# A change to a kernel

A Trainium2 kernel in raw Bass. Each change is traced through the code before it is run; then its result is given, and at the end why.

## The inputs

From the reference program:

~~~python
D_MODEL = 1024
BATCH = 1
SEQ = 512
DEPTH = 2
DEC_BATCH = 8
DEC_SEQ = 16
PAST_LEN = 256
CHUNK = 64
Q_BLOCK = 128
N_A = DEPTH // 2
N_B = DEPTH - N_A
SB_HEADS = 16
SB_HEAD_DIM = D_MODEL // SB_HEADS
SB_WIDTH = SB_HEADS * SB_HEAD_DIM
DA_HEADS = 8
DA_HEAD_DIM = D_MODEL // (2 * DA_HEADS)
DA_V_DIM = 2 * DA_HEAD_DIM
DA_WIDTH = DA_HEADS * DA_V_DIM
DA_QK_WIDTH = DA_HEADS * 2 * DA_HEAD_DIM
ROT_DIM = DA_HEAD_DIM // 4
ROPE_THETA = 500000.0
NORM_EPS = 1e-6
MASK_VALUE = -1e30
kernel_name = "yoco_stickbreak_diffattn_stream_step"
_drawn_inputs = setup_inputs
def setup_inputs(seed: int = 0) -> dict:
    key = jax.random.key(seed)
    ks = jax.random.split(key, 32)
    f32 = jnp.float32
    D = D_MODEL
    sd = D ** -0.5
    def nrm(k, shape, s=1.0):
        return jax.random.normal(k, shape, f32) * s
    def gain(k, shape):
        return 1.0 + 0.05 * jax.random.normal(k, shape, f32)
    return {
        "x_prompt": nrm(ks[0], (BATCH, SEQ, D)),
        "x_sample": nrm(ks[1], (DEC_BATCH, DEC_SEQ, D)),
        "c_prompt": nrm(ks[2], (BATCH, D)),
        "c_sample": nrm(ks[3], (DEC_BATCH, D)),
        "cache_a_k": nrm(ks[4], (N_A, DEC_BATCH, PAST_LEN, SB_HEADS, SB_HEAD_DIM)),
        "cache_a_v": nrm(ks[5], (N_A, DEC_BATCH, PAST_LEN, SB_HEADS, SB_HEAD_DIM)),
        "cache_b_k": nrm(ks[6], (DEC_BATCH, PAST_LEN, DA_HEADS, 2, DA_HEAD_DIM)),
        "cache_b_v": nrm(ks[7], (DEC_BATCH, PAST_LEN, DA_HEADS, DA_V_DIM)),
        "ln_pre_a": gain(ks[8], (N_A, D)),
        "ln_post_a": gain(ks[9], (N_A, D)),
        "mod_w_a": nrm(ks[10], (N_A, D, 3 * D), sd),
        "mod_b_a": nrm(ks[11], (N_A, 3 * D), 0.02),
        "w_in_a": nrm(ks[12], (N_A, D, 4 * SB_WIDTH), sd),
        "w_out_a": nrm(ks[13], (N_A, SB_WIDTH, D), SB_WIDTH ** -0.5),
        "ln_kv": gain(ks[14], (D,)),
        "mod_w_kv": nrm(ks[15], (D, 2 * D), sd),
        "mod_b_kv": nrm(ks[16], (2 * D,), 0.02),
        "w_kv_b": nrm(ks[17], (D, DA_QK_WIDTH + DA_WIDTH), sd),
        "ln_pre_b": gain(ks[18], (N_B, D)),
        "ln_post_b": gain(ks[19], (N_B, D)),
        "mod_w_b": nrm(ks[20], (N_B, D, 3 * D), sd),
        "mod_b_b": nrm(ks[21], (N_B, 3 * D), 0.02),
        "w_in_b": nrm(ks[22], (N_B, D, DA_QK_WIDTH + DA_WIDTH), sd),
        "w_out_b": nrm(ks[23], (N_B, DA_WIDTH, D), DA_WIDTH ** -0.5),
        "lambda_q1": nrm(ks[24], (N_B, DA_HEAD_DIM), 0.1),
        "lambda_k1": nrm(ks[25], (N_B, DA_HEAD_DIM), 0.1),
        "lambda_q2": nrm(ks[26], (N_B, DA_HEAD_DIM), 0.1),
        "lambda_k2": nrm(ks[27], (N_B, DA_HEAD_DIM), 0.1),
        "subln_b": gain(ks[28], (N_B, DA_V_DIM)),
    }
def setup_inputs(seed=0):
    import zlib
    import numpy as np
    out = dict(_drawn_inputs(seed))
    spreads = {}
    factors = {'mod_b_kv': 2.701, 'lambda_q1': 5.746, 'lambda_k1': 8.0}
    for name, (base, spread) in spreads.items():
        noise = np.random.default_rng([zlib.crc32(name.encode()), seed]).standard_normal(out[name].shape)
        drawn = base * np.exp(spread * noise) if base else spread * noise
        out[name] = __import__('jax').numpy.asarray(drawn.astype(out[name].dtype))
    for name, factor in factors.items():
        out[name] = (out[name] * factor).astype(out[name].dtype)
    return out
~~~

## The kernel

This version passes the check below. Parts that the changes do not touch are left out, as marked.

~~~python
import math
from contextlib import ExitStack
import numpy as np
import concourse.bass as bass
from concourse import mybir
from concourse.alu_op_type import AluOpType as ALU
F32 = mybir.dt.float32
BF16 = mybir.dt.bfloat16
F32R = mybir.dt.float32r
ACT = mybir.ActivationFunctionType
AX = mybir.AxisListType
P = 128
D = 1024
KT = D // P
SEQ = 512
NT = SEQ // P
NSEQ = 8
NEW = 16
TT = NT + 1
TOK = TT * P
PAST = 256
PK = PAST // P
KEYS = PAST + NEW
# ... lines 24 to 26 left out
ROWS = 1 + NSEQ
SCALE = HD ** -0.5
EPS = 1e-6
# ... lines 30 to 40 left out
def constant_table():
# ... lines 42 to 52 left out
    for i in range(TT):
        pos = (P * i + p) if i < NT else PAST + p % NEW
# ... lines 55 to 68 left out
def build(nc, i, o):
    ctx = ExitStack()
    with ctx:
# ... lines 72 to 83 left out
        X, RA, RB, RC, RD, KN = (region(20) for _ in range(6))
# ... lines 85 to 100 left out
        G = [sb(f"gate_{l}", [P, 2, D]) for l in "ab"]
# ... lines 102 to 113 left out
        ysq = sb("ysq", [P, 2, TT])
        yvar = sb("yvar", [P, 3, TT])
# ... lines 116 to 120 left out
        PIECES = [(0, 1), (1, 2), (2, 4), (4, 6), (6, 8)]
        NF = len(PIECES)
# ... lines 123 to 134 left out
        xh2, hkv32, hb32 = tok(RC), feat(RD), feat(RB)
# ... lines 136 to 153 left out
        vnewb = [qbT[:, 2 * b:2 * b + 2, 0:SEQ] for b in range(2)]
# ... lines 155 to 160 left out
        osq = qbT[:, 4:6, 0:SEQ]
        ps = [ctx.enter_context(nc.psum_tensor(f"bank{b}", [P, NC], F32)) for b in range(8)]
# ... lines 163 to 192 left out
                  ("yb", wob, 0), ("yb", wob, 1)]
        SL = 4
# ... lines 195 to 202 stand in the diff
                    count[e] += 1
                    freed[ci, t].append((e, count[e]))
        mods = [("a", i["mod_w_a"][0], c) for c in range(6)] + [("kv", i["mod_w_kv"], c) for c in range(4)] \
            + [("b", i["mod_w_b"][0], c) for c in range(6)]
        order = [0] * NF + [4, 5, 14, 15, 6, 7, 8, 9, 10, 11, 12, 13]
        tasks, task_end = [], []
        for pos, m in enumerate(order):
            if mods[m][2] >= 4:
                tasks += [(pos, 0), (pos, 1)]
            elif pos < NF or (pos - NF) % 2 == 0:
                tasks.append((pos, 0))
            task_end.append(len(tasks))
        def sum_of(pos):
            return pos if pos < NF else NF + (pos - NF) // 2
        def mod_bank(n):
            return ps[7] if n >= NF else ps[5]
        def tasks_of(ci):
            return [n for n, (pos, _) in enumerate(tasks) if pos in (NF + 2 * ci, NF + 2 * ci + 1)]
        BATCHES = SL * YA
        batches_at = {divmod(h, 2): (2 * e, 2 * e + 1) for e, h in enumerate((7, 10, 14, 17, 20, 23, 27, 30, 33, 36, 40, 43))}
# ... lines 223 to 225 left out
        for ci in range(YA):
            end = event_slots[2 * ci + 1]
            summed_at[end] = ci
            if ci == YA - 1:
                task_at.update({(end + 1, kk): n for kk, n in enumerate(tasks_of(ci))})
                continue
# ... lines 232 to 248 left out
        s_whi, s_wlo, s_wu = sem("w_high"), sem("w_low"), sem("w_slot_used")
        s_mu, s_macc, s_msum, s_mout, s_mdone = (sem(n) for n in (
            "mod_slot_used", "mod_first_summed", "mod_partial_read", "mod_out", "mod_read"))
# ... lines 252 to 258 stand in the diff
        s_stored = {n: sem("stored_" + n) for n in ("ak", "av", "bk", "bv")}
        s_rot = sem("rotated")
        s_yv, s_ysr, s_yr, s_x2, s_xr, s_xs, s_skv = (sem(n) for n in (
            "y_variance", "y_sqrt", "y_rstd", "x_updated", "x_back", "x_spilled", "samples_kv"))
# ... lines 263 to 265 left out
        s_ghi, s_glo, s_g, s_gr = ([sem(f"g_{n}_{l}") for l in "ab"] for n in ("w_high", "w_low", "projected", "read"))
# ... lines 267 to 282 left out
        def wait_slot_used(eng, n):
            ci, s = divmod(n, SL)
            if s == SL - 1:
                eng.wait_ge(s_pj, TT * (ci + 1))
            else:
                eng.wait_ge(s_wu, (SL - 1) * ci + s + 1)
        def wait_read(eng, ci, t):
            for e, v_ in freed[ci, t]:
                eng.wait_ge({"act": s_pjA, "dve": s_pjV}[e], v_)
        def wait_chunk_read(eng, ci):
# ... lines 293 to 299 stand in the diff
            OPENING += [("p", PIECES[q][0]), ("q", q), ("p", PIECES[q][0] + 1)]
        def piece_of(k):
            return next(q for q, (k0, k1) in enumerate(PIECES) if k0 <= k < k1)
        STAGES = [("xa", OPENING, (6, 7)), ("qa", ALL, (6,)), ("ka", ALL, (6,)),
                  ("xb", MIXED, (5, 6, 7)), ("kb", ALL, (5, 6, 7)),
                  ("q1b", HALVES[0], (5, 6, 7)), ("q2b", HALVES[1], (4, 5, 6, 7)),
                  ("og", ALL[2:] + ALL[:2], (7, 6, 5))]
        tr_of, uses = {}, []
        for st, groups, banks in STAGES:
            tr_of[st] = []
            for g, grp in enumerate(groups):
                engines = ["dve"] if (st == "xb" and grp[0] == "s") or st == "og" or grp[0] == "q" else ["act"] if st == "xa" \
                    else ["act", "dve"] if st == "xb" else [("act", "dve")[g % 2]]
                tr_of[st].append((len(uses), grp))
                uses.append((engines, banks[g % len(banks)]))
        def tr_done(n, e):
            return sum(e in u for u, _ in uses[:n + 1])
        def wait_tr_read(eng, n):
            for e in uses[n][0]:
                eng.wait_ge({"act": s_trA, "dve": s_trV}[e], tr_done(n, e))
        def wait_group_read(eng, st, grp):
            wait_tr_read(eng, next(n for n, g in tr_of[st] if g == grp))
        def wait_stage_read(eng, st):
            n = tr_of[st][-1][0]
# ... lines 324 to 326 left out
        def tr_dst(dst, grp):
            kind, k = grp
            return dst[:, k, 0:SEQ] if kind == "p" else dst[:, 4 * k:4 * k + 4, SEQ:TOK]
        def tr_bank(n, grp):
            b = ps[uses[n][1]]
            if grp[0] == "q":
                a = PIECES[grp[1]][1] - PIECES[grp[1]][0]
                return b[:, 0:a * P].rearrange("p (a n) -> p a n", a=a)
            return b[:, :] if grp[0] == "p" else b[:, :].rearrange("p (a n) -> p a n", a=4)
        beside = {}
        start_steps = {(1, 1): [("first", 2)], (1, 3): [("second", 2)], (1, 4): [("turn", 4), ("turn", 5)],
# ... lines 338 to 344 stand in the diff
        for idx in range(len(ALL)):
            for stage, ci in (("qa", A0 + 2), ("ka", A0 + 4)):
                beside.setdefault((ci, idx + 1) if idx < 7 else (ci + 1, idx - 6), []).append((stage, idx))
            beside.setdefault((YB - 2, idx // 2), []).append(("kb", idx))
        for idx in range(len(HALVES[0])):
            beside.setdefault((YB - 1, idx + 3), []).append(("q1b", idx))
        H_BASE = {"xa": 0, "ya": KT, "kv": 2 * KT, "b": 3 * KT, "yb": 4 * KT}
        h_src = {"xa": h32a, "ya": feat(RB), "kv": hkv32, "b": hb32, "yb": gT[1]}
        def split_ready(eng, name, k):
# ... lines 354 to 356 left out
            elif name == "kv":
                n = next(n for n, g in tr_of["xb"] if g == ("p", k))
# ... lines 359 to 363 left out
                wait_slot_used(eng, SL * 11 + k // 2)
            else:
# ... lines 366 to 373 stand in the diff
        turned = [("k", 0, c) for c in range(4)]
        for s in range(NSEQ):
# ... lines 376 to 379 left out
        def bank_a(use):
            return ps[(0, 1, 7)[turned.index(use) % 3]]
        def bank_b(use):
            return ps[(0, 1, 7)[turned_b.index(use) % 3]]
        block = ctx.enter_context(nc.Block())
        @block.sync
        def _(sp):
            sp.dma_start(cin, i["cT"]).then_inc(s_c, 16)
            sp.dma_start(const[:, 0:C_EXP], i["consts"][:, 0:C_EXP]).then_inc(s_const, 16)
            def load_first(q):
                k0, k1 = PIECES[q]
                for a in range(2):
                    w = P * (k1 - k0)
                    sp.dma_start(first[q][:, :, w * a:w * (a + 1)],
                                 i["mod_w_a"][0].rearrange("(k p) n -> p k n", p=P)[:, :, D * a + P * k0:D * a + P * k1])\
# ... lines 395 to 401 left out
            def load_batch(m):
# ... lines 403 to 409 left out
                _, w, c = mods[order[NF + 2 * ci]]
# ... lines 411 to 434 left out
            for l, (bias, ln) in enumerate(((i["mod_b_a"], i["ln_post_a"]), (i["mod_b_b"], i["ln_post_b"]))):
                sp.dma_start(gvec[l][0], bias[0, 2 * D:3 * D].partition_broadcast(P)).then_inc(s_gb, 16)
# ... lines 437 to 444 left out
            def gates(l, slots, between):
                def one(p):
                    sp.dma_start(wraw[p % 2].rearrange("p (k n) -> p k n", k=KT), gcols[l][:, :, P * p:P * (p + 1)])\
# ... lines 448 to 474 left out
            gates(0, SL * YA, early_a)
            sp.wait_ge(s_glo[0], HEAD + PAIRS)
            load(SL * YA)
            load(SL * YA + 1)
# ... lines 479 to 492 left out
            sp.dma_start(x[:, 0:NT, :], i["x_prompt"].rearrange("b (t p) n -> p (b t) n", p=P)).then_inc(s_xr, 16)
# ... lines 494 to 501 stand in the diff
            def load_kb(s, b):
                sp.wait_ge(d_kt, s * 4 + (HEAD - 4))
# ... lines 504 to 516 left out
            gates(1, SL * YB, early_b)
# ... lines 518 to 522 left out
            for s in range(2, NSEQ - 1):
                load_kb(s + 1, (s + 1) % 2)
                load_vb(s, s % 2)
                if s == NSEQ - 2:
                    sp.wait_ge(d_kt, HEAD + 4 * (NSEQ - 1))
                    load(SL * YB)
                    load(SL * YB + 1)
# ... lines 530 to 533 left out
            load(SL * YB + 2)
            load(SL * YB + 3)
            sp.wait_ge(s_tr, tr_of["og"][-1][0] + 1)
            sp.dma_start(x[:, :, :], x_scratch).then_inc(s_xr, 16)
            for n in range(SL * YB + 4, SL * len(chunks)):
                load(n)
            for t in range(TT):
                sp.wait_ge(s_x2, TT + t + 1)
# ... lines 542 to 545 left out
        def _(pool):
# ... lines 547 to 557 left out
            def stage_new(s, b, kt_src, q_src, kt_dst, q_dst, done, z_done):
                pool.wait_ge(z_done, s * 2 + HEAD)
                new = bass.ds(s * NEW + SEQ, NEW)
                copies = [(kt_dst[b][:, :, PAST:KEYS], kt_src[:, :, new]), (q_dst[0:HD, :, 0:NEW], q_src[0:HD, :, new]),
                          (q_dst[HD:P, :, NEW:32], q_src[HD:P, :, new])]
                for n, (dst, src) in enumerate(copies):
                    nc.gpsimd.tensor_copy(dst, src).then_inc(done, 1)
# ... lines 565 to 575 left out
            pool.wait_ge(s_tr, tr_of["kb"][-1][0] + 1)
# ... lines 577 to 594 left out
        def _(act):
# ... lines 596 to 603 left out
            def x_square(stage, dst, t):
                nc.scalar.activation(dst[:, t, :], x[:, t, :], ACT.Square,
                                     accum_out=ss[:, TT * stage + t:TT * stage + t + 1]).then_inc(s_ss, 1)
            def x_root(a, n):
# ... lines 608 to 615 stand in the diff
                if n >= SL * len(chunks):
                    return
                act.wait_ge(s_w[n % 2], 16 * (n // 2 + 1))
                if n >= 2:
                    wait_slot_used(act, n - 2)
                nc.scalar.activation(whl[:, n % 2, 0, :], wraw[n % 2], ACT.Copy).then_inc(s_whi, 1)
            def h_high(name, k):
                split_ready(act, name, k)
# ... lines 624 to 652 stand in the diff
                    if c == 1:
                        return y_end(int(ci >= YB))
# ... lines 655 to 657 left out
                for t in range(TT):
                    for e, v_ in freed[ci, t]:
                        if e == "act":
                            act.wait_ge(s_pj, TT * ci + t + 1)
                            nc.scalar.activation(dst_of[kind][:, t, NC * (c % 2):NC * (c % 2 + 1)], ps[t][:, :],
                                                 ACT.Copy).then_inc(s_pjA, 1)
            def read_group(stage, idx, dst):
                n, grp = tr_of[stage][idx]
                if "act" in uses[n][0]:
                    act.wait_ge(s_tr, n + 1)
                    nc.scalar.activation(tr_dst(dst, grp), tr_bank(n, grp), ACT.Copy).then_inc(s_trA, 1)
# ... lines 669 to 672 left out
            def stream(c0, c1, split=1, ahead=0, gates=None):
                for n in range(SL * c0, SL * c1):
                    if SL * c0 + split <= n + 1 < SL * c1 + ahead:
                        w_high(n + 1)
                    for stage, idx in beside_slot(n):
                        read_group(stage, idx, tr_out[stage])
                    if gates is not None and n == SL * c1 - 1:
                        wait_slot_used(act, n - 1)
                        g_high(gates, 0, 0)
                    if n % SL == SL - 1:
                        read(n // SL)
                    if n // SL == 11:
                        for k in range(2 * (n % SL), 2 * (n % SL) + 2):
                            h_high("b", k)
            def affine(dst, k, bank, vs):
                nc.scalar.activation(dst, bank, ACT.Identity, bias=modT[:, vs, k, 0:1], scale=modT[:, vs + 1, k, 0:1])\
                    .then_inc(s_trA, 1)
            act.wait_ge(s_const, 16)
            nc.scalar.activation(small[:, 5:6], const[:, C_ID:C_ID + 1], ACT.Sqrt)
            for pos, t in enumerate(X_ORDER):
                act.wait_ge(s_x[t], 16)
                x_square(0, xh, t)
                x_root(t, pos + 1)
            w_high(0)
            for n, (kind, k) in tr_of["xa"]:
                if kind == "p":
                    act.wait_ge(s_mdone, piece_of(k) + 1)
                    act.wait_ge(s_tr, n + 1)
                    affine(h32a[:, k, 0:SEQ], k, tr_bank(n, (kind, k)), 0)
                    h_high("xa", k)
                    if k % 2 and k < KT - 1:
                        w_high(k // 2 + 1)
            nc.scalar.activation(small[:, 5:6], const[:, C_ID:C_ID + 1], ACT.Sigmoid)
# ... lines 706 to 718 stand in the diff
                nc.scalar.activation(gT[l][:, p, 320 * half:320 * (half + 1)], ps[7][:, 0:320], ACT.Copy).then_inc(s_gr[l], 1)
            act.wait_ge(s_mdone, task_end[NF + 3])
# ... lines 721 to 790 left out
            w_high(SL * YA)
            sample_a(NSEQ - 1, 1, False, silus=(0, 1))
            h_high("ya", 0)
            w_high(SL * YA + 1)
            for k in range(2, KT):
                silu(0, k)
                h_high("ya", k - 1)
            h_high("ya", KT - 1)
            stream(YA, B0, split=2)
            modulate(hkv32)
# ... lines 801 to 807 stand in the diff
                act.wait_ge(b_nb, p * NT + (HEAD + u + 1))
                act.wait_ge(b_t, p * NT + (HEAD + u - 1))
                for c in range(2):
                    nc.scalar.activation(pr[:, u % 2, c, 0:w], ps[2 * (u % 2) + c][:, 0:w], ACT.Exp,
                                         bias=small[:, 16 + 4 * u + c:17 + 4 * u + c], scale=SCALE,
# ... lines 813 to 847 left out
            def exps_s(s):
                for g in range(2):
                    act.wait_ge(d_nb, s * 2 + (HEAD + g + 1))
                    act.wait_ge(d_wt, s + HEAD)
                    nc.scalar.activation(spr[:, g, :], ps[2 + g][:, 0:KEYS], ACT.Exp, bias=small[:, 18 + g:19 + g],
# ... lines 853 to 882 left out
            def head_root(columns, n):
                act.wait_ge(s_ov, n)
                nc.scalar.activation(osum[:, columns], osum[:, columns], ACT.Sqrt).then_inc(s_osr, 1)
# ... lines 886 to 913 left out
        def _(dve):
# ... lines 915 to 923 left out
            nc.vector.memset(epsilon[:, :], EPS).then_inc(s_cz, 1)
            def inverse_root(a, pos=None):
                dve.wait_ge(s_sqrt, (a if pos is None else pos) + 1)
                nc.vector.reciprocal(rstd[:, a:a + 1], ss[:, a:a + 1]).then_inc(s_rstd, 1)
            def normed(stage, dst, t, done, pos=None):
                a = TT * stage + t
                dve.wait_ge(s_rstd, (a if pos is None else pos) + 1)
                nc.vector.tensor_scalar(dst[:, t, :], x[:, t, :], rstd[:, a:a + 1], None, ALU.mult).then_inc(done, 1)
            def read_partial(m):
                if m >= 2:
                    dve.wait_ge(s_mout, task_end[max(pos for pos in range(len(order)) if sum_of(pos) == m - 2)])
# ... lines 935 to 946 left out
            def finish_task(n):
                pos, r = tasks[n]
                group, _, c = mods[order[pos]]
                dve.wait_ge(s_mout, n + 1)
                if pos < NF:
                    k, w = slice(*PIECES[pos]), PIECES[pos][1] - PIECES[pos][0]
# ... lines 953 to 955 left out
                    link(nc.vector.tensor_tensor(scale, sc, b1, ALU.add))
                    link(nc.vector.tensor_scalar(scale, scale, 1.0, None, ALU.add))
                    link(nc.vector.tensor_tensor(scale, scale, ln, ALU.mult))
                    nc.vector.tensor_tensor(modT[:, 0, k, :], sh, b0, ALU.add).then_inc(s_mdone, 1)
                elif c < 4:
                    vi = {"a": 0, "kv": 2, "b": 4}[group] + c // 2
                    dst = modT[:, vi, :, :]
                    split = dst.rearrange("p (h f) r -> p h f r", h=2)
                    bias = biasT[:, vi, :].rearrange("p (h f) -> p h f", h=2).unsqueeze(3).to_broadcast([P, 2, 4, ROWS])
                    src = mod_bank(n)[:, 0:KT * ROWS].rearrange("p (f h r) -> p h f r", f=4, h=2)
                    if vi % 2 == 0:
                        nc.vector.tensor_tensor(split, src, bias, ALU.add).then_inc(s_mdone, 1)
                    else:
                        link(nc.vector.tensor_tensor(split, src, bias, ALU.add))
                        ln = lnT[:, vi // 2, :].unsqueeze(2).to_broadcast([P, KT, ROWS])
                        link(nc.vector.tensor_scalar(dst, dst, 1.0, None, ALU.add))
                        nc.vector.tensor_tensor(dst, dst, ln, ALU.mult).then_inc(s_mdone, 1)
                else:
                    layer = 0 if group == "a" else 1
                    half = slice(NC * (c - 4), NC * (c - 3))
                    dve.wait_ge(s_gb, 64)
                    dst = G[layer][:, r, half]
                    link(nc.vector.tensor_tensor(dst, ps[7][:, :], gvec[layer][0][:, half], ALU.add))
                    nc.vector.tensor_tensor(dst, dst, gvec[layer][1][:, half], ALU.mult).then_inc(s_mdone, 1)
            def w_low(n):
                if n >= SL * len(chunks):
                    return
                dve.wait_ge(s_whi, n + 1)
                nc.vector.tensor_tensor(whl[:, n % 2, 1, :], wraw[n % 2], whl[:, n % 2, 0, :].bitcast(F32), ALU.subtract)\
                    .then_inc(s_wlo, 1)
            def h_low(name, k):
                dve.wait_ge(s_hhi, H_BASE[name] + k + 1)
# ... lines 988 to 1022 stand in the diff
                    if c == 1:
# ... lines 1024 to 1029 stand in the diff
                        if e == "dve":
                            dve.wait_ge(s_pj, TT * ci + t + 1)
                            nc.vector.tensor_copy(dst_of[kind][:, t, NC * (c % 2):NC * (c % 2 + 1)], ps[t][:, :])\
                                .then_inc(s_pjV, 1)
                    if ci == YB - 1 and t < NT:
                        rotate_tile(t)
            def read_group(stage, idx, dst):
                n, grp = tr_of[stage][idx]
                if "dve" in uses[n][0]:
                    dve.wait_ge(s_tr, n + 1)
                    nc.vector.tensor_copy(tr_dst(dst, grp), tr_bank(n, grp)).then_inc(s_trV, 1)
# ... lines 1041 to 1044 left out
            def stream(c0, c1, split=1, ahead=0, gates=None):
                for n in range(SL * c0, SL * c1):
                    ci, s = divmod(n, SL)
                    if SL * c0 + split <= n + 1 < SL * c1 + ahead:
                        w_low(n + 1)
                    if n == SL * (YB - 1):
                        wait_chunk_read(dve, YB - 2)
                        rotate(qbn, gate0, 0, PAIRS)
                    for stage, idx in beside_slot(n):
                        read_group(stage, idx, tr_out[stage])
                    if gates is not None and n == SL * c1 - 1:
                        g_low(gates, 0, 0)
                    if (n, 0) in task_at:
                        finish_task(task_at[n, 0])
                    if s == SL - 1:
                        read(ci)
                    if (n, 1) in task_at:
                        finish_task(task_at[n, 1])
                    if n in summed_at:
                        read_partial(NF + summed_at[n])
                    if ci == 11:
                        h_low("b", 2 * s)
                        h_low("b", 2 * s + 1)
                    if n == SL * 10 - 1:
                        wait_chunk_read(dve, 9)
                        rotate(kbn, gate0, 0, 2 * PAIRS)
            def x_norm(pos):
                t = X_ORDER[pos]
                inverse_root(t, pos)
                normed(0, xh, t, s_xh0, pos)
            def sample_affine(dst, n, j, vs):
                k = slice(*PIECES[j]) if vs == 0 else slice(4 * j, 4 * (j + 1))
                w = k.stop - k.start
                d = dst[:, k, SEQ:TOK].rearrange("p k (s q) -> p k s q", s=NSEQ)
# ... lines 1079 to 1085 left out
            def samples_a(q):
                n = next(n for n, grp in tr_of["xa"] if grp == ("q", q))
                dve.wait_ge(s_mdone, q + 1)
                dve.wait_ge(s_tr, n + 1)
# ... lines 1090 to 1118 left out
            nc.vector.tensor_reduce(small[:, 0:2], lamv[:, 0:3:2, :], AX.X, ALU.add).then_inc(s_lam, 1)
            link(nc.vector.tensor_scalar(subs[:, :], subs[:, :], 1.0 - LAMBDA_INIT, None, ALU.mult))
            def rotate_tile(t):
                wait_read(dve, YB - 1, t)
                dve.wait_ge(s_rot, 2 + t)
                rotate(qbn, gate0[:, 3 * PAIRS * HALF * t:], PAIRS, 2 * PAIRS, t, t + 1)
            def rotate(a, tmp, c0, c1, t0=0, t1=TT):
# ... lines 1126 to 1137 left out
                nc.vector.tensor_tensor(x2, tm[2], tm[0], ALU.add).then_inc(s_rot, 1)
            stream(A0, YA, SL, gates=0)
            dve.wait_ge(s_stored["ak"], 32)
            def scan(p, u):
# ... lines 1142 to 1144 left out
                st = stay[:, u % 4, w - 1:0:-1]
# ... lines 1146 to 1166 left out
            def read_v(p):
                dve.wait_ge(a_av, p + (HEAD + 1))
                nc.vector.tensor_copy(qT[:, p, 0:SEQ], ps[6][:, :]).then_inc(a_or, 1)
# ... lines 1170 to 1181 left out
            def scans_s(s):
                for g in range(2):
                    dve.wait_ge(c_sig, s * 2 + (HEAD + g + 1))
                    dve.wait_ge(c_mul, s * 2 + (HEAD + g - 1))
                    st = sstay[:, g, KEYS - 1:0:-1]
                    nc.vector.tensor_tensor_scan(sex[:, g, 0:KEYS - 1][:, ::-1], st, st, 1.0, ALU.mult, ALU.bypass)\
# ... lines 1188 to 1192 left out
            def take_o(s):
                dve.wait_ge(c_ot, s + (HEAD + 1))
                for h in range(2):
                    rows = slice(HD * h, HD * (h + 1))
                    own = bank_a(("o", s, 0))[rows, 0:2 * P].rearrange("p (a n) -> p a n", a=PAIRS)[:, :, NEW * h:NEW * (h + 1)]
                    ins = nc.vector.tensor_copy(qT[rows, :, bass.ds(s * NEW + SEQ, NEW)], own)
# ... lines 1199 to 1207 left out
            w_low(SL * YA)
            take_o(NSEQ - 1)
            dve.wait_ge(c_od, HEAD + NSEQ)
            for k in range(KT):
                dve.wait_ge(s_gact, k + 1)
                nc.vector.tensor_tensor(qT[:, k, :], qT[:, k, :], gT[0][:, k, :], ALU.mult).then_inc(s_gate, 1)
                if k >= 2:
                    h_low("ya", k - 1)
                if k == 0:
                    h_low("ya", 0)
                if k == 1:
                    w_low(SL * YA + 1)
            h_low("ya", KT - 1)
            stream(YA, B0, split=2)
            def both(idx):
                n, (kind, k) = tr_of["xb"][idx]
                dve.wait_ge(s_tr, n + 1)
                if kind == "p":
                    dve.wait_ge(s_trA, tr_done(n, "act"))
                    prompt_affine(hb32, n, k, 4).then_inc(s_trV, 1)
                else:
                    dve.wait_ge(s_skv, k + 1)
                    sample_affine(hb32, n, k, 4).then_inc(s_trV, 1)
            def samples_kv(idx):
# ... lines 1232 to 1258 stand in the diff
                mx, nb = small[:, 12:14], small[:, 16 + 4 * u:18 + 4 * u]
                dve.wait_ge(b_s, p * NT + (HEAD + u + 1))
# ... lines 1261 to 1266 left out
            def combine(p, u):
# ... lines 1268 to 1276 left out
                nc.vector.scalar_tensor_tensor(pr[:, u % 2, 0, 0:w], pr[:, u % 2, 1, 0:w], small[:, c1:c1 + 1],
                                               pr[:, u % 2, 0, 0:w], ALU.mult, ALU.add).then_inc(b_w, 1)
# ... lines 1279 to 1290 left out
            link(nc.vector.tensor_scalar(neglam[:, :], small[:, 10:11], -LAMBDA_INIT, None, ALU.add))
            link(nc.vector.scalar_tensor_tensor(sgn[:, :], const[:, C_M1:C_M1 + 1], neglam[:, 0:1],
                                                const[:, C_M0:C_M0 + 1], ALU.mult, ALU.add))
# ... lines 1294 to 1319 left out
            def head_sums(t):
                dve.wait_ge(s_osq, t + (HEAD + 1))
                out = osum[:, bass.ts(t, PAIRS)]
                nc.vector.tensor_reduce(out, osq.rearrange("p c (h e) -> p c h e", e=P), AX.X, ALU.add).then_inc(s_oss, 1)
            def head_variance(c0, c1):
                dve.wait_ge(s_oss, HEAD + c1)
                c = slice(PAIRS * c0, PAIRS * c1)
                nc.vector.tensor_scalar(osum[:, c], osum[:, c], 1.0 / P, EPS, ALU.mult, ALU.add).then_inc(s_ov, 1)
# ... lines 1328 to 1335 left out
            def gate_groups(groups):
                for n, grp in groups:
                    dve.wait_ge(s_tr, n + 1)
                    dve.wait_ge(s_gact, KT + (KT if grp[0] == "s" else grp[1] + 1))
# ... lines 1340 to 1385 left out
        def _(pe):
# ... lines 1387 to 1389 left out
            def keep_warm(bank, n):
                for _ in range(n):
                    mm(bank[:, 0:P], ident, ident, start=True, stop=True)
# ... lines 1393 to 1397 left out
            def second(n):
                pos, r = tasks[n]
                pe.wait_ge(s_msum, sum_of(pos) + 1)
# ... lines 1401 to 1413 left out
                else:
                    r0 = HD * ((pos - NF) % 2)
                    rows = slice(r0, r0 + HD)
                    for a, part in enumerate((msum_high, msum_low)):
                        last = mm(bank[:, :], spread[rows, P * r:P * (r + 1)], part((pos - NF) // 2)[rows],
# ... lines 1419 to 1441 left out
            def turn(stage, idx):
                src = tr_src[stage]
                n, (kind, k) = tr_of[stage][idx]
                same = [m for m in range(n) if uses[m][1] == uses[n][1]]
                if same:
                    wait_tr_read(pe, same[-1])
                if stage == "og":
                    pe.wait_ge(s_og, NT if kind == "p" else TT)
                for b in range(PIECES[k][1] - PIECES[k][0] if kind == "q" else 4):
                    t, f = (b, k) if kind == "p" else (NT, PIECES[k][0] + b if kind == "q" else 4 * k + b)
                    if stage == "xa":
                        if idx == 1 and t == X_ORDER[-1]:
                            keep_warm(ps[0], 7)
                        pe.wait_ge(s_xh0, X_ORDER.index(t) + 1)
                    if stage == "og" and t == NT:
                        f = 2 * (f % 4) + f // 4
                    if stage == "xb":
                        ready, mine = (s_xh, NORM_DVE) if t in NORM_DVE else (s_xhA, NORM_ACT)
                        pe.wait_ge(ready, mine.index(t) + 1)
                    last = tp(ps[uses[n][1]][:, P * b:P * (b + 1)], src[:, t, P * f:P * (f + 1)], ident)
                last.then_inc(s_tr, 1)
            tr_src = {"xa": xh, "qa": qnat, "ka": knat, "xb": xh2, "kb": kbn, "q1b": qbn, "q2b": qbn, "og": obuf}
            natural_ready = {"qa": lambda: wait_chunk_read(pe, A0 + 1), "ka": lambda: wait_chunk_read(pe, A0 + 3),
                             "kb": lambda: pe.wait_ge(s_rot, 1), "q1b": lambda: pe.wait_ge(s_rot, 2)}
            def project(ci, name):
# ... lines 1467 to 1481 stand in the diff
                        if what == "first":
                            first_mod(n_)
                        elif what == "second":
# ... lines 1485 to 1491 stand in the diff
                            if idx == 0:
                                natural_ready[stage]()
                            turn(stage, idx)
# ... lines 1495 to 1499 left out
                    w = [whl[:, n % 2, a, :].rearrange("p (k n) -> p k n", k=2)[:, kk, :] for a in range(2)]
                    tt = slice(P * t, P * (t + 1))
# ... lines 1502 to 1508 stand in the diff
                    for m in batches_at.get((n, kk), ()):
                        side_mods(m)
# ... lines 1511 to 1519 left out
            turn("xa", 0)
            keep_warm(ps[0], 10)
            turn("xa", 1)
            first_mod(1)
            turn("xa", 2)
            turn("xa", 3)
            second(1)
            for ci in range(A0, YA):
                project(ci, "xa")
            def gate(l, p, b, n):
# ... lines 1530 to 1534 left out
                w = [whl[:, b, a, :].rearrange("p (k n) -> p k n", k=KT) for a in range(2)]
                for k in (2 * kq, 2 * kq + 1):
                    tt = slice(320 * half, 320 * (half + 1))
                    last = parts(ps[7][:, 0:320], (w[0][:, k, :], w[1][:, k, :]), (hhi[:, k, tt], hlo[:, k, tt]),
                                 k == 0, k == KT - 1)
# ... lines 1540 to 1579 left out
            for two in range(2):
                wait_read(pe, YA - 1, 2 * two)
                wait_read(pe, YA - 1, 2 * two + 1)
                scores_a(0, two)
            pe.wait_ge(s_mdone, len(tasks))
            wait_chunk_read(pe, YA - 1)
# ... lines 1586 to 1623 left out
            def turn_o(s, b):
                pe.wait_ge(c_or, s + (HEAD + 1))
                read_a(*turned[turned.index(("o", s, 0)) - 3])
# ... lines 1627 to 1664 left out
            pe.wait_ge(c_at, HEAD + 2 * NSEQ)
            pe.wait_ge(c_krA, HEAD + 2 * NSEQ)
# ... lines 1667 to 1675 stand in the diff
            for ci in range(B0, YB):
                project(ci, "kv" if ci < B0 + 4 else "b")
# ... lines 1678 to 1716 left out
            for u in range(2):
                wait_read(pe, YB - 1, 2 * u)
                wait_read(pe, YB - 1, 2 * u + 1)
                scores_b(0, u)
            wait_chunk_read(pe, YB - 1)
# ... lines 1722 to 1792 left out
~~~

## The check

Each version is built for the chip and then run in the instruction-level simulator with its race detector on. The run must end, and the outputs must be finite and agree with the reference within bounds. A version can fail by a data race, a semaphore race, a deadlock, NaN or inf, wrong values, a read of memory that it has not written, or a refusal by the build. The simulator fills memory that was never written with NaN and refuses most reads of bytes that still belong to an earlier tile. The race detector takes semaphore waits and drains, with what follows from them, as order. Queue order serves between TensorE's matmuls and transposes, except in the row-tile case below; on another engine it does not order a compute instruction's write after an earlier compute instruction's read, whatever the distance. It also counts as data races, when nothing orders them, two engines on one PSUM bank and 32-partition quadrant, reads included; two matmuls from different row tiles of one tiling mode into one bank and quadrant; and two Pool instructions in which different Q7 cores both read or both write the same 16 partitions, the cores being counted from each operand's start partition. A wait on an engine's compute instruction covers its earlier compute instructions. Most reads of SBUF or PSUM bytes last written under another tensor's name are refused, padding included.

## Change 1, to the kernel above

~~~diff
--- before.py
+++ after.py
@@ -195,8 +195,10 @@
         A0, YA, B0, YB = 0, 6, 8, 14
         dst_of = {"ak": knat, "av": v, "aq": qnat, "bk": kbn, "bv": vb, "bq": qbn}
         freed, count = {}, {"act": 0, "dve": 0}
+        def tiles(ci):
+            return [NT] + list(range(NT)) if ci == YA + 1 else list(range(TT))
         for ci, (kind, _, _) in enumerate(chunks):
-            for t in range(TT):
+            for t in tiles(ci):
                 engines = ("act", "dve") if kind[0] == "y" else (("act", "dve")[t % 2],)
                 freed[ci, t] = []
                 for e in engines:
@@ -252,7 +254,7 @@
         s_dve = sem("dve_chain")
         s_ss, s_sqrt, s_rstd, s_xh0, s_xh, s_xhA = (sem(n) for n in (
             "squares_summed", "sqrt_done", "rstd_ready", "normed_first", "normed_dve", "normed_act"))
-        NORM_DVE, NORM_ACT = (0, 2, 4), (1, 3)
+        NORM_DVE, NORM_ACT = (0, 1, 3), (NT, 2)
         s_tr, s_trA, s_trV = sem("transposed"), sem("transposed_read_act"), sem("transposed_read_dve")
         s_pj, s_pjA, s_pjV = sem("projected"), sem("projected_read_act"), sem("projected_read_dve")
         s_hhi, s_hlo, s_hhs, s_hls = sem("h_high"), sem("h_low"), sem("h_high_samples"), sem("h_low_samples")
@@ -293,7 +295,7 @@
             for t in (TT - 2, TT - 1):
                 wait_read(eng, ci, t)
         ALL = [("s", 0), ("s", 1)] + [("p", k) for k in range(KT)]
-        MIXED = [("p", 0), ("s", 0), ("p", 1), ("p", 2), ("p", 3), ("s", 1)] + [("p", k) for k in range(4, KT)]
+        MIXED = [("s", 0), ("p", 0), ("p", 1), ("p", 2), ("s", 1), ("p", 3)] + [("p", k) for k in range(4, KT)]
         HALVES = [[("s", 0)] + [("p", k) for k in range(4)], [("p", k) for k in range(4, KT)] + [("s", 1)]]
         OPENING = [("q", 0), ("p", 0), ("q", 1), ("p", 1)]
         for q in (2, 3, 4):
@@ -338,7 +340,7 @@
                        (2, 1): [("turn", 6)], (2, 3): [("first", 3)], (3, 0): [("second", 3)], (3, 1): [("turn", 7)],
                        (3, 2): [("turn", 8)], (4, 0): [("turn", 9), ("first", 4)], (4, 2): [("second", 4)],
                        (4, 3): [("turn", 10)], (5, 0): [("turn", 11)], (5, 3): [("turn", 12)]}
-        for k, idx in ((1, 3), (2, 4), (3, 5), (3, 6), (4, 7), (5, 8), (5, 9)):
+        for k, idx in ((1, 3), (1, 4), (2, 5), (3, 6), (4, 7), (5, 8), (5, 9)):
             beside.setdefault((B0, k), []).append(("xb", idx))
         for k, idx in ((0, 4), (0, 5), (1, 6), (1, 7), (3, 8), (3, 9)):
             beside.setdefault((YB, k), []).append(("og", idx))
@@ -366,8 +368,6 @@
                 wait_group_read(eng, "og", ("p", k))
         def h_columns(name):
             return slice(0, SEQ if name == "yb" else TOK)
-        def split_behind(idx):
-            return {1: (0,), 2: (1,), 3: (2,), 4: (3,), 6: (4,), 7: (5,), 8: (6,), 9: (7,)}.get(idx, ())
         tr_out = {"ka": kT, "qa": qT, "kb": kbT, "q1b": qbT}
         def beside_slot(n):
             return [g for k in (2 * (n % SL), 2 * (n % SL) + 1) for g in beside.get((n // SL, k), []) if g[0] in tr_out]
@@ -494,8 +494,8 @@
             sp.dma_start(x[:, NT, :], i["x_sample"].rearrange("s q n -> (s q) n")).then_inc(s_xr, 16)
             for n in range(SL * YA + 2, SL * B0 + 2):
                 load(n)
-            for t in range(TT):
-                sp.wait_ge(s_x2, t + 1)
+            for pos, t in enumerate(tiles(YA + 1)):
+                sp.wait_ge(s_x2, pos + 1)
                 sp.dma_start(x_scratch[:, t, :], x[:, t, :]).then_inc(s_xs, 16)
             for n in range(SL * B0 + 2, SL * YB):
                 load(n)
@@ -608,8 +608,8 @@
                 act.wait_ge(s_ss, n)
                 nc.scalar.activation(ss[:, a:a + 1], ss[:, a:a + 1], ACT.Sqrt, bias=epsilon[:, :], scale=1.0 / D)\
                     .then_inc(s_sqrt, 1)
-            def x_normed(dst, t):
-                act.wait_ge(s_rstd, TT + t + 1)
+            def x_normed(dst, t, pos):
+                act.wait_ge(s_rstd, TT + pos + 1)
                 nc.scalar.activation(dst[:, t, :], x[:, t, :], ACT.Copy, scale=rstd[:, TT + t:TT + t + 1])\
                     .then_inc(s_xhA, 1)
             def w_high(n):
@@ -624,29 +624,34 @@
                 n = h_columns(name)
                 nc.scalar.activation(hhi[:, k, n], h_src[name][:, k, n], ACT.Copy).then_inc(s_hhi, 1)
             def y_root(layer, t):
-                act.wait_ge(s_yv, layer * TT + t + 1)
-                nc.scalar.activation(yvar[:, 2, t:t + 1], yvar[:, 1, t:t + 1], ACT.Sqrt).then_inc(s_ysr, 1)
+                act.wait_ge(s_yv, layer + 1)
+                act.wait_ge(s_pjA, freed[(YA, YB)[layer] + 1, t][0][1])
+                nc.scalar.activation(yvar[:, 2, t:t + 1], ysq[:, 1, t:t + 1], ACT.Sqrt, bias=yvar[:, 1, t:t + 1])\
+                    .then_inc(s_ysr, 1)
             def y_square(ci, t):
-                act.wait_ge(s_pj, TT * ci + t + 1)
+                act.wait_ge(s_pj, TT * ci + tiles(ci).index(t) + 1)
                 act.wait_ge(s_pjA, freed[ci, t][0][1] - 1)
                 nc.scalar.activation(junk[t % 2], ps[t][:, :], ACT.Square, scale=D ** -0.5,
                                      accum_out=ysq[:, chunks[ci][2], t:t + 1]).then_inc(s_pjA, 1)
             def y_end(layer):
-                for t in range(TT):
+                order = tiles((YA, YB)[layer] + 1)
+                def x_sum(pos):
+                    act.wait_ge(s_x2, pos + 1)
+                    x_square(1, xh2, order[pos])
+                    x_root(TT + order[pos], TT + pos + 1)
+                for pos, t in enumerate(order):
                     y_square((YA, YB)[layer] + 1, t)
-                    if layer == 0 and t:
-                        act.wait_ge(s_x2, t)
-                        x_square(1, xh2, t - 1)
                     y_root(layer, t)
-                    if layer == 0 and t:
-                        x_root(TT + t - 1, TT + t)
-                        if t - 1 in NORM_ACT:
-                            x_normed(xh2, t - 1)
+                    if layer == 0 and pos:
+                        if pos > 1 and order[pos - 2] in NORM_ACT:
+                            x_normed(xh2, order[pos - 2], pos - 2)
+                        x_sum(pos - 1)
                 if layer == 0:
-                    act.wait_ge(s_x2, TT)
-                    x_square(1, xh2, NT)
-                    x_root(TT + NT, 2 * TT)
+                    if order[NT - 1] in NORM_ACT:
+                        x_normed(xh2, order[NT - 1], NT - 1)
                     w_high(SL * B0)
+                    x_sum(NT)
+                    w_high(SL * B0 + 1)
             def read(ci):
                 kind, c = chunks[ci][0], chunks[ci][2]
                 if kind[0] == "y":
@@ -706,13 +711,13 @@
             stream(A0, YA, SL, gates=0)
             def modulate(dst):
                 for idx, (n, (kind, k)) in enumerate(tr_of["xb"]):
-                    if "act" in uses[n][0]:
-                        act.wait_ge(s_tr, n + 1)
-                        affine(dst[:, k, 0:SEQ], k, tr_bank(n, (kind, k)), 2)
-                    for k_ in split_behind(idx):
-                        h_high("kv", k_)
-                    if idx in (2, 6):
-                        w_high(SL * B0 + (1 if idx == 2 else 2))
+                    if kind == "s":
+                        continue
+                    act.wait_ge(s_tr, n + 1)
+                    affine(dst[:, k, 0:SEQ], k, tr_bank(n, (kind, k)), 2)
+                    h_high("kv", k)
+                    if k in (2, 4):
+                        w_high(SL * B0 + (2 if k == 2 else 3))
             act.wait_ge(s_stored["ak"], 32)
             def read_g(l, p, half):
                 act.wait_ge(s_g[l], p * 2 + (HEAD + half + 1))
@@ -801,7 +806,7 @@
             act.wait_ge(s_xs, 16 * TT)
             act.wait_ge(s_lam, 1)
             nc.scalar.activation(small[:, 2:4], small[:, 0:2], ACT.Exp).then_inc(s_lamx, 1)
-            stream(B0, YB, 3, gates=1)
+            stream(B0, YB, SL, gates=1)
             act.wait_ge(s_stored["bk"], 32)
             def exps(p, u):
                 w = P * (NT - u)
@@ -988,35 +993,37 @@
                 n = h_columns(name)
                 nc.vector.tensor_tensor(hlo[:, k, n], h_src[name][:, k, n], hhi[:, k, n].bitcast(F32), ALU.subtract)\
                     .then_inc(s_hlo, 1)
-            def y_variance(layer, t):
-                nc.vector.tensor_scalar(yvar[:, 1, t:t + 1], ysq[:, 0, t:t + 1], ysq[:, 1, t:t + 1], EPS, ALU.add, ALU.add)\
-                    .then_inc(s_yv, 1)
+            def y_bias(layer):
+                dve.wait_ge(s_pjA, freed[(YA, YB)[layer], NT][0][1])
+                nc.vector.tensor_scalar(yvar[:, 1, :], ysq[:, 0, :], EPS, None, ALU.add).then_inc(s_yv, 1)
             def y_gated(ci, t):
                 c = chunks[ci][2]
                 dve.wait_ge(s_pjA, freed[ci, t][0][1])
-                if c == 1:
-                    y_variance(int(ci >= YB), t)
                 gate = G[int(ci >= YB)][:, int(t == NT), NC * c:NC * (c + 1)]
                 nc.vector.tensor_tensor(ysb[:, t, NC * c:NC * (c + 1)], ps[t][:, :], gate, ALU.mult).then_inc(s_pjV, 1)
             def y_end(layer):
-                for t in range(TT):
-                    y_gated((YA, YB)[layer] + 1, t)
-                    dve.wait_ge(s_ysr, layer * TT + t + 1)
+                ci = (YA, YB)[layer] + 1
+                order = tiles(ci)
+                for pos, t in enumerate(order):
+                    y_gated(ci, t)
+                    dve.wait_ge(s_ysr, layer * TT + pos + 1)
                     nc.vector.reciprocal(yvar[:, 0, t:t + 1], yvar[:, 2, t:t + 1]).then_inc(s_yr, 1)
-                    if layer == 0 and t:
-                        inverse_root(TT + t - 1)
-                    dve.wait_ge(s_yr, layer * TT + t + 1)
+                    if layer == 0 and pos > 1:
+                        inverse_root(TT + order[pos - 2], TT + pos - 2)
+                    dve.wait_ge(s_yr, layer * TT + pos + 1)
                     dve.wait_ge(s_xr, 32 + 16 * layer)
-                    dve.wait_ge(s_pjV, freed[(YA, YB)[layer] + 1, t][1][1])
+                    dve.wait_ge(s_pjV, freed[ci, t][1][1])
                     nc.vector.scalar_tensor_tensor(x[:, t, :], ysb[:, t, :], yvar[:, 0, t:t + 1], x[:, t, :],
                                                    ALU.mult, ALU.add).then_inc(s_x2, 1)
-                    if layer == 0 and t - 1 in NORM_DVE:
-                        dve.wait_ge(s_x2, t)
-                        normed(1, xh2, t - 1, s_xh)
+                    if layer == 0 and pos > 1 and order[pos - 2] in NORM_DVE:
+                        normed(1, xh2, order[pos - 2], s_xh, TT + pos - 2)
                 if layer == 0:
-                    dve.wait_ge(s_x2, TT)
-                    inverse_root(TT + NT)
-                    normed(1, xh2, NT, s_xh)
+                    inverse_root(TT + order[NT - 1], TT + NT - 1)
+                    w_low(SL * B0)
+                    inverse_root(TT + order[NT], TT + NT)
+                    for pos in (NT - 1, NT):
+                        if order[pos] in NORM_DVE:
+                            normed(1, xh2, order[pos], s_xh, TT + pos)
             def read(ci):
                 kind, c = chunks[ci][0], chunks[ci][2]
                 if kind[0] == "y":
@@ -1024,6 +1031,7 @@
                         return y_end(int(ci >= YB))
                     for t in range(TT):
                         y_gated(ci, t)
+                    y_bias(int(ci >= YB))
                     return
                 for t in range(TT):
                     for e, v_ in freed[ci, t]:
@@ -1232,27 +1240,27 @@
                 n, (_, j) = tr_of["xb"][idx]
                 dve.wait_ge(s_tr, n + 1)
                 sample_affine(hkv32, n, j, 2).then_inc(s_skv, 1)
-            samples_kv(1)
-            w_low(SL * B0)
+            samples_kv(0)
+            both(0)
             h_low("kv", 0)
-            both(0)
             both(1)
             h_low("kv", 1)
+            w_low(SL * B0 + 1)
             both(2)
-            w_low(SL * B0 + 1)
+            h_low("kv", 2)
             both(3)
-            h_low("kv", 2)
+            samples_kv(4)
+            w_low(SL * B0 + 2)
+            h_low("kv", 3)
             both(4)
-            h_low("kv", 3)
-            samples_kv(5)
             both(5)
-            for idx in range(6, 10):
-                both(idx)
-                h_low("kv", idx - 2)
-                if idx == 6:
-                    w_low(SL * B0 + 2)
+            for k in range(4, KT):
+                h_low("kv", k)
+                both(k + 2)
+                if k == 4:
+                    w_low(SL * B0 + 3)
             dve.wait_ge(s_xs, 16 * TT)
-            stream(B0, YB, 3, gates=1)
+            stream(B0, YB, SL, gates=1)
             dve.wait_ge(s_stored["bk"], 32)
             def maxes(p, u):
                 w = P * (NT - u)
@@ -1467,15 +1475,18 @@
                 steps = [(k, t) for k in range(KT) for t in range(TT)]
                 if ci >= YA - 1:
                     if ci in (YA + 1, YB + 1):
-                        steps[-4 * TT:] = [(k, t) for k0 in (4, 6) for t in range(2) for k in (k0, k0 + 1)] \
-                            + [(k, t) for t in range(2, TT) for k in range(4, KT)]
+                        order = tiles(ci)
+                        steps[-4 * TT:] = [(k, t) for k0 in (4, 6) for t in order[:2] for k in (k0, k0 + 1)] \
+                            + [(k, t) for t in order[2:] for k in range(4, KT)]
                     else:
                         steps[-2 * TT:] = [(k, t) for t in range(TT) for k in (KT - 2, KT - 1)]
                 if ci == YB:
                     late = [(k, NT) for k in range(KT // 2)]
                     early = [(k, t) for k in range(KT // 2) for t in range(NT)]
                     steps = early + late + steps[TT * KT // 2:]
-                for k, t in steps:
+                opens = {k: steps.index(next(st for st in steps if st[0] == k)) for k in range(KT)}
+                ends = {k: max(n for n, st in enumerate(steps) if st[0] == k) for k in range(KT)}
+                for step, (k, t) in enumerate(steps):
                     s, kk = divmod(k, 2)
                     n = SL * ci + s
                     for what, n_ in start_steps.get((k, t), []) if ci == A0 else []:
@@ -1485,7 +1496,7 @@
                             second(n_)
                         else:
                             turn("xa", n_)
-                    if t == 0:
+                    if step == opens[k]:
                         if kk == 0:
                             pe.wait_ge(s_wlo, n + 1)
                         for stage, idx in beside.get((ci, k), []):
@@ -1502,7 +1513,7 @@
                     last = parts(ps[t][:, :], (hhi[:, k, tt], hlo[:, k, tt]), w, k == 0, k == KT - 1)
                     if k == KT - 1:
                         last.then_inc(s_pj, 1)
-                    if t < NT:
+                    if step < ends[k]:
                         continue
                     if kk and s < SL - 1:
                         last.then_inc(s_wu, 1)
@@ -1667,9 +1678,8 @@
             pe.wait_ge(c_krV, HEAD + 2 * NSEQ)
             for ci in range(YA, B0):
                 project(ci, "ya")
+            turn("xb", 0)
             keep_warm(ps[7], 24)
-            turn("xb", 0)
-            keep_warm(ps[7], 10)
             turn("xb", 1)
             turn("xb", 2)
             keep_warm(ps[0], 12)
~~~

### Trace

1. The diff, hunk by hunk.
- `tiles(ci)` gives `[4,0,1,2,3]` for chunk 7 (YA+1) and `0..4` elsewhere; it orders the `freed` counts.
- `NORM_DVE=(0,1,3)`, `NORM_ACT=(4,2)`: semaphores `s_xh`, `s_xhA`, buffer `xh2`.
- `MIXED` is s0,p0,p1,p2,s1,p3,p4..p7 on banks 5,6,7 in turn; `beside` at B0 is renumbered; `split_behind` goes.
- SP spills `x` in the new order, on `s_x2`.
- ACT: `x_normed` takes `pos`; `y_root` folds the variance into the Sqrt bias; `y_end` and `modulate` are reordered; `w_high(33)` and `w_high(35)` move; stream split is SL.
- DVE: `y_bias` replaces `y_variance`; `y_end`, the `both` sequence and `w_low` 32..35 are reordered.
- PE: chunk 7 step order, `opens`/`ends`; `turn("xb",0)` goes before `keep_warm(ps[7],24)` and ten warm matmuls go.

2. PE steps in chunk 7. The first 20 steps stay k=0..3, t=0..4. Then come (4,4),(5,4),(4,0),(5,0),(6,4),(7,4),(6,0),(7,0), then t=1,2,3 with k=4..7. `last.then_inc(s_pj, 1)` fires for t=4,0,1,2,3, so s_pj reaches 36..40 in `tiles` order. ACT waits on `TT * ci + tiles(ci).index(t) + 1`: t=4 gives 36, t=3 gives 40. Each matches.
 `opens[4]` is (4,4), the first use of slot 30, so `s_wlo` is waited before it. `ends[5]` is (5,3), so `s_wu` rises only after slot 30's last read. For YB the reordering leaves opens at (k,0) and ends at (k,4), as `t == 0` and `t < NT` gave. The side batches lie in slots below 24, where ends are also (k,4).

3. `freed` counts. ACT squares and DVE gates in chunk 7 follow 4,0,1,2,3, as `for t in tiles(ci)` counts them. `wait_chunk_read` uses tiles 3 and 4; tile 3 is now last and covers all. Chunk 7's k=0 starts go 0..4 and chunk 6 is read 0..4, so the bank release stays in order.

4. Does `junk[t % 2]` collide? The order is junk 0,0,1,0,1, so tiles 4 and 0 write the same half back to back. `act.wait_ge(s_pjA, freed[ci, t][0][1] - 1)` makes each square wait for the one before. Closed.

5. The variance. `y_bias` waits for `freed[YA, NT][0][1]`, the last square of the c=0 chunk, then writes `yvar[:, 1, :] = ysq0 + EPS` and increments `s_yv` once per layer; `y_root` waits `layer + 1`. It also waits for its own square's s_pjA, which orders the ACT read of `ysq[:,1,t]`. The result sqrt(ysq1 + ysq0 + EPS) equals the old value. The bias is a [P,1] fp32 SBUF pointer, legal for ACTIVATE, which by the Trainium skill's ScalarE page computes func(scale·in+bias).
 Layer 1 overwrites: DVE rewrites `yvar[:,1,:]` after waiting s_ysr up to 5, so ACT's bias reads are done. ACT rewrites `ysq[:,0,t]` after s_yv≥1. ACT rewrites `ysq[:,1,t]` after its own read by way of s_x2≥5, which follows DVE's s_ysr waits. Closed.

6. DVE lost `dve.wait_ge(s_x2, t)`. Is `normed` reading `x[:,t,:]` after its write? `normed` waits s_rstd, whose `inverse_root` waited s_sqrt; ACT's `x_root` waited s_ss, whose square waited `s_x2, pos + 1`. At pos=3, `normed(0)` waits s_rstd≥7, from s_sqrt≥7, from s_x2≥2: tile 0 was the second update. The last `inverse_root` waits s_sqrt≥10, so s_x2≥5; this also orders layer 1's rewrites of `ysb` and `yvar[:,0]` on DVE. ACT's own overwrite of `xh2` by `x_normed` follows its square through s_ss and s_rstd. Closed.

7. Does `y_end(0)` deadlock?
- ACT pos 0: square and root of 4. Pos 1: square and root of 0, then s_x2≥1. Pos 2: square and root of 1, then s_rstd≥6, then s_x2≥2.
- DVE pos 0 and 1 give s_x2=2 needing only s_ysr 1 and 2. Pos 2 needs s_ysr 3, issued before ACT's s_rstd wait, then s_sqrt≥6 from ACT pos 1; that gives s_rstd 6.
- Pos 4: DVE needs s_sqrt≥8, from `x_sum(2)` in ACT pos 3, which needs s_x2≥3. It holds.
- Tail: DVE `inverse_root` needs s_sqrt≥9, from `x_sum(3)` (s_x2≥4). `w_low(32)` waits s_whi≥33; ACT issues `w_high(32)` after `x_normed(2)` (s_rstd≥9, already given), then `x_sum(4)` (s_x2≥5). No cycle.
 `w_high(33)` needs s_pj≥40 and load 33, which SP issues before its s_x2 waits.

8. Norm indices. DVE norms 0 (pos 3), 1 (pos 4), 3 (tail), in the order of (0,1,3). ACT norms 4, then 2, in the order of (4,2). `turn("xb",0)` reads tile 4 at s_xhA≥1; p0 needs s_xh 1, 2, 3 and s_xhA 2. Right tiles, right counts.

9. Slots and banks at B0. Indices 0..9 use banks 5,6,7,5,6,7,5,6,7,5.
- k=1: turns 3 and 4 need both(0) and both(1), issued before `w_low(33)`.
- ACT `w_high(34)` needs s_wu≥25, the end of k=1. h_high/h_low 0 and 1 precede it on their engines; load 34 needs only w 32's readers and the spill.
- k=2: turn 5 needs both(2), before `w_low(34)`; PE waits s_wlo≥34. k=3: turn 6 needs both(3), also before it.
- `w_high(35)` needs s_wu≥26, the end of k=3, which needs `h_low("kv",3)`; that comes after `w_low(34)`, which itself needs only s_wu 25. ACT reaches h_high 4 once turn 6, at k=3's opening, is done.
- k=4: turn 7 needs both(4), before `w_low(35)`. k=5: turns 8 and 9 need both(5) and both(6), also before it.
 No cycle. The split_ready lines are partly left out, but samples_kv(0) precedes k=0 and samples_kv(4) precedes both `w_low(34)` and h_low 4. `stream(..., SL)` starts with w 36 on both engines, so none is skipped or doubled.

10. ACT and DVE on one bank. `both` waits `s_trA, tr_done(n, "act")` before its prompt read; sample groups are DVE-only and `modulate` skips `"s"`. samples_kv(4) reads bank 6 only after s_tr for index 4, which came after both readers of index 1. No collision.

11. `keep_warm(ps[7],24)` now follows turn 0, which adds order rather than removing it; turn 2 follows it on TensorE. `keep_warm(ps[0],12)` comes after turn 1, whose s_xh≥3 follows every chunk 7 read. `hhi` rewrites for "kv" follow s_tr of index 1, after chunk 7's matmuls. The first `xh2` write is now tile 4 of RC; RC's aliases are left out, but tile 0 was already written at that stage and the attention phase precedes chunk 6.

12. Spill: SP waits `s_x2, pos + 1` and sends `x[:, t]` in the same order. The 80 of s_xs is unchanged.

13. Nothing found fails. The riskiest access is DVE's `normed` read of `x` without its s_x2 wait; `inverse_root`'s s_sqrt wait with ACT's `act.wait_ge(s_x2, pos + 1)` closes it. The small remainder is aliasing in unprinted lines. The forecast is a pass.

Verdict before the run: it passes the check (chance of passing: 86 in 100).

### Result

The version passed the check. It also gave the right result on a Trainium2 chip.

## Why change 1 passed

A near version deadlocked:

~~~text
DeadlockException: Deadlock detected!
simulate(): machine quiescent with 44 timeline(s) still parked — deadlock:
  core 0 I-1510: parked on SemWait { wait: SyncWait { sync_type: semaphore, id: 137, ant_name: Some("rstd_ready"), wait_mode: sem_ge_imm, wait_value: Some(6), wait_reg: None }, receive_overhead_ns: 8 }
  core 0 I-3194: parked on SemWait { wait: SyncWait { sync_type: semaphore, id: 145, ant_name: Some("projected_read_act"), wait_mode: sem_ge_imm, wait_value: Some(26), wait_reg: None }, receive_overhead_ns: 7 }
[cut]
~~~

From that version to this one:

~~~diff
--- before.py
+++ after.py
@@ -644,8 +644,10 @@
                     y_root(layer, t)
                     if layer == 0 and pos:
+                        if pos > 1 and order[pos - 2] in NORM_ACT:
+                            x_normed(xh2, order[pos - 2], pos - 2)
                         x_sum(pos - 1)
-                        if order[pos - 1] in NORM_ACT:
-                            x_normed(xh2, order[pos - 1], pos - 1)
                 if layer == 0:
+                    if order[NT - 1] in NORM_ACT:
+                        x_normed(xh2, order[NT - 1], NT - 1)
                     w_high(SL * B0)
                     x_sum(NT)
~~~

The riskiest place is the two-way exchange in `y_end(0)`. DVE now runs `inverse_root` two positions behind, under `pos > 1`, so the reciprocal for position 0 (tile 4, which is in `NORM_ACT`) comes only in DVE's position 2, after `y_gated(ci, 1)`.

The near version called `x_normed` for `order[pos - 1]` right after `x_sum(pos - 1)`. In ACT's position 1 that waits for `s_rstd` ≥ 5+0+1 = 6, the parked `rstd_ready` 6. DVE's position 2 waits for the square of tile 1. Its `s_pjA` count is 18 (chunks 0 to 5) + 5 (chunk 6) + 3 = 26, the parked `projected_read_act` 26. ACT would issue that square only after its wait. The message does not name the engines; the counts make this pair likely.

Here ACT's position 2 issues `y_square` and `y_root` for tile 1 first, then `x_normed(xh2, order[pos - 2], pos - 2)`. DVE can gate tile 1, pass `s_ysr` ≥ 3 and find `s_sqrt` ≥ 6, already due from ACT's position 1. Tile 2 at position 3 is normed after the loop, matching DVE's tail `inverse_root`.

The rule comes from the code, with the message in support: two in-order queues must not each wait for something that the other issues later.

The trace in hindsight. Step 7 decided it: it walks both queues and puts the square and root of tile 1 ahead of `s_rstd` ≥ 6. Step 13 ranked `normed` as riskiest instead.

Step 7: "needing only s_ysr 1 and 2" is false. DVE also waits for `s_pjA` 24 and 25 and for `s_xr` 32; `s_pjA` is the semaphore in the near deadlock.

Step 9: "which itself needs only s_wu 25" is false. `w_low(34)` waits for `s_whi` ≥ 35, and `w_high(34)` also waits for `s_w[0]` ≥ 288. Neither changes the verdict.

Step 9 rested on left-out load and `split_ready` lines, step 11 on left-out aliases of RC. The pass settles both doubts for the simulator; the correct chip result is separate evidence.

To carry over. When one engine's step in a two-engine pipeline is delayed by a position, recheck each wait on its result in the other engine: the waiting engine must first issue everything the delayed step needs.
